# A change to a kernel

A Trainium2 kernel in raw Bass. Each change is traced through the code before it is run; then its result is given, and at the end why.

## The inputs

From the reference program:

~~~python
D_MODEL = 2048
BATCH = 1
SEQ = 256
DEPTH = 1
MIX_WIDTH = D_MODEL
SSM_WIDTH = MIX_WIDTH // 2
ATTN_WIDTH = MIX_WIDTH - SSM_WIDTH
SSM_GROUP = 16
SSM_GROUPS = SSM_WIDTH // SSM_GROUP
SSM_STATE = 64
HEAD_DIM = 64
N_HEADS = ATTN_WIDTH // HEAD_DIM
Q_BLOCK = 128
D_FF = ((8 * D_MODEL // 3 + 255) // 256) * 256
N_MOD = 6
EPS = 1e-6
DT_MIN = 1e-3
DT_MAX = 1e-1
IN_COLS = SSM_WIDTH + 3 * ATTN_WIDTH
kernel_name = "hybrid_s5_stickbreaking_adaln_block"
_drawn_inputs = setup_inputs
def setup_inputs(seed: int = 0) -> dict:
    key = jax.random.key(seed)
    ks = jax.random.split(key, 24)
    f32 = jnp.float32
    nrm = lambda k, shape, s: (jax.random.normal(k, shape, f32) * s)
    x = jax.random.normal(ks[0], (BATCH, SEQ, D_MODEL), f32)
    c = jax.random.normal(ks[1], (BATCH, D_MODEL), f32)
    w_ada = nrm(ks[2], (DEPTH, D_MODEL, N_MOD * D_MODEL), D_MODEL ** -0.5)
    b_ada = nrm(ks[3], (DEPTH, N_MOD * D_MODEL), 0.01)
    g_mix = 1.0 + nrm(ks[4], (DEPTH, D_MODEL), 0.02)
    w_in = nrm(ks[5], (DEPTH, D_MODEL, IN_COLS), D_MODEL ** -0.5)
    a_re = -0.5 + nrm(ks[6], (DEPTH, SSM_GROUPS, SSM_STATE), 0.01)
    a_im = (math.pi * jnp.arange(SSM_STATE, dtype=f32))[None, None, :] + nrm(ks[7], (DEPTH, SSM_GROUPS, SSM_STATE), 0.01)
    log_dt = jax.random.uniform(ks[8], (DEPTH, SSM_GROUPS), f32, math.log(DT_MIN), math.log(DT_MAX))
    b_re = nrm(ks[9], (DEPTH, SSM_GROUPS, SSM_STATE, SSM_GROUP), (2 * SSM_GROUP) ** -0.5)
    b_im = nrm(ks[10], (DEPTH, SSM_GROUPS, SSM_STATE, SSM_GROUP), (2 * SSM_GROUP) ** -0.5)
    c_re = nrm(ks[11], (DEPTH, SSM_GROUPS, SSM_GROUP, SSM_STATE), SSM_STATE ** -0.5)
    c_im = nrm(ks[12], (DEPTH, SSM_GROUPS, SSM_GROUP, SSM_STATE), SSM_STATE ** -0.5)
    d_skip = nrm(ks[13], (DEPTH, SSM_GROUPS, SSM_GROUP), 1.0)
    w_glu = nrm(ks[14], (DEPTH, SSM_WIDTH, SSM_WIDTH), SSM_WIDTH ** -0.5)
    q_gain = 1.0 + nrm(ks[15], (DEPTH, HEAD_DIM), 0.02)
    k_gain = 1.0 + nrm(ks[16], (DEPTH, HEAD_DIM), 0.02)
    g_ssm_out = 1.0 + nrm(ks[17], (DEPTH, SSM_WIDTH), 0.02)
    g_attn_out = 1.0 + nrm(ks[18], (DEPTH, ATTN_WIDTH), 0.02)
    w_out = nrm(ks[19], (DEPTH, MIX_WIDTH, D_MODEL), MIX_WIDTH ** -0.5)
    g_ffn = 1.0 + nrm(ks[20], (DEPTH, D_MODEL), 0.02)
    w_gate = nrm(ks[21], (DEPTH, D_MODEL, D_FF), D_MODEL ** -0.5)
    w_up = nrm(ks[22], (DEPTH, D_MODEL, D_FF), D_MODEL ** -0.5)
    w_down = nrm(ks[23], (DEPTH, D_FF, D_MODEL), D_FF ** -0.5)
    return {"x": x, "c": c, "w_ada": w_ada, "b_ada": b_ada, "g_mix": g_mix, "w_in": w_in,
            "a_re": a_re, "a_im": a_im, "log_dt": log_dt, "b_re": b_re, "b_im": b_im,
            "c_re": c_re, "c_im": c_im, "d_skip": d_skip, "w_glu": w_glu,
            "q_gain": q_gain, "k_gain": k_gain, "g_ssm_out": g_ssm_out, "g_attn_out": g_attn_out,
            "w_out": w_out, "g_ffn": g_ffn, "w_gate": w_gate, "w_up": w_up, "w_down": w_down}
def setup_inputs(seed=0):
    import zlib
    import numpy as np
    out = dict(_drawn_inputs(seed))
    spreads = {}
    factors = {'b_ada': 3.413,
     'g_mix': 5.591,
     'a_re': 8.0,
     'q_gain': 8.0,
     'k_gain': 8.0,
     'g_ssm_out': 7.675,
     'g_attn_out': 7.515,
     'g_ffn': 4.33}
    for name, (base, spread) in spreads.items():
        noise = np.random.default_rng([zlib.crc32(name.encode()), seed]).standard_normal(out[name].shape)
        drawn = base * np.exp(spread * noise) if base else spread * noise
        out[name] = __import__('jax').numpy.asarray(drawn.astype(out[name].dtype))
    for name, factor in factors.items():
        out[name] = (out[name] * factor).astype(out[name].dtype)
    return out
~~~

## The kernel

This version passes the check below. Parts that the changes do not touch are left out, as marked.

~~~python
import math
from contextlib import ExitStack
import numpy as np
import concourse.bass as bass
from concourse import mybir
P = 128
D = 2048
T = 256
KD = D // P
SW = 1024
KS = SW // P
GROUPS, GH, NS = 64, 16, 64
ST = GROUPS * NS // P
DH = 64
FF = 5632
KF = FF // P
NMOD = 6 * D
EPS = 1e-6
TC = 128
NC = T // TC
CK, CW = 2, 512
RAW, SPL, ADA = 8, 4, 4
FB = CW // P
IN_B, IN_C = 4 * SW // CW, KD // CK
GLU_B, GLU_C = SW // CW, KS // CK
OUT_B, OUT_C = D // CW, KD // CK
UP_B, UP_C = 2 * FF // CW, KD // CK
DN_B, DN_C = D // CW, KF // CK
# ... lines 29 to 32 left out
ALL_C = DN_C0 + DN_B * DN_C
# ... lines 34 to 37 left out
ADA_G = NMOD // CW
ADA_C = KD // CK
ADA_IN0 = 2 * D // CW
ADA_MID0 = ADA_IN0 + IN_B
ADA_UP0 = ADA_MID0 + 4
def build(nc, a):
    f32, f32r, bf16, i32 = mybir.dt.float32, mybir.dt.float32r, mybir.dt.bfloat16, mybir.dt.int32
    ALU, ACT, AX = mybir.AluOpType, mybir.ActivationFunctionType, mybir.AxisListType
    ds = bass.ds
    def chunks(w):
        return w.rearrange("(c t p) n -> c p t n", t=CK, p=P)
# ... lines 49 to 52 left out
    with ctx:
        def sb(name, shape, dt=f32):
            return ctx.enter_context(nc.sbuf_tensor(name, shape, dt))
        def sem(name):
            return ctx.enter_context(nc.semaphore(name))
        raw = sb("raw", [P, RAW, CK, CW])
        hi = sb("hi", [P, SPL, CK, CW], f32r)
        lo = sb("lo", [P, SPL, CK, CW], f32r)
        resid = sb("resid", [P, KD, T])
        xs_at = (nc.sbuf_base + 31) // 32 * 32
        xs = sb("xs", [P, KD, 2 * T], f32r)
        ar_at = (nc.sbuf_base + 31) // 32 * 32
# ... lines 65 to 72 left out
        vec1 = sb("vec1", [P, P])
        vec2 = sb("vec2", [P, 106])
        mods = sb("mods", [P, NMOD // P])
        a_mix = sb("a_mix", [P, KD])
        a_ffn = sb("a_ffn", [P, KD])
        cs = sb("cs", [P, KD])
# ... lines 79 to 82 left out
        def over(name, base, at, shape, dt=f32):
            return nc.alloc_sbuf_tensor_at(name, shape, dt, offset=base + 4 * at)
        tabs = over("tabs", ar_at, 0, [P, 2, ST, TC])
        uqkv = over("uqkv", ar_at, 8192, [P, 32, T])
        b_bar = over("b_bar", ar_at, 16384, [P, 2, ST, GH])
        ada_acc = over("ada_acc", ar_at, 17408, [P, 2, CW])
        ada_raw = over("ada_raw", ar_at, 18432, [P, ADA, CK, CW])
        x_tok = over("x_tok", ar_at, 8192, [P, 2, D])
        x_n = over("x_n", ar_at, 8192, [P, KD, T])
        b_raw = over("b_raw", ar_at, 12288, [P, 2, ST, GH])
        rows = over("rows", ar_at, 13312, [P, 2, P])
        ldt = over("ldt", ar_at, 13568, [P, GROUPS])
        tiny = over("tiny", ar_at, 13632, [P, 24, ST])
        tiny_i = over("tiny_i", ar_at, 14400, [P, ST], i32)
        nrm = over("nrm", ar_at, 14432, [P, T])
        sqx = over("sqx", ar_at, 14720, [P, 2, 2, T])
        ptmp = over("ptmp", xs_at, 0, [P, 2, ST, TC // 2])
        ptiny = over("ptiny", xs_at, 4096, [P, 3, ST])
        btmp = over("btmp", xs_at, 4224, [P, 2, ST, GH])
        c_raw = over("c_raw", xs_at, 0, [P, KS, 2, NS])
        bx = over("bx", xs_at, 1024, [P, 2, 4, 2, GH])
        cx = over("cx", xs_at, 1280, [P, 2, 2, NS])
# ... lines 105 to 125 left out
        acc = ctx.enter_context(nc.psum_tensor("acc", [P, 8, 512], f32))
        def ps(bank, lo_=0, n=512):
            return acc[:, bank, lo_:lo_ + n]
        rows_in, x_in, b_in, c_in, out_done = sem("rows_in"), sem("x_in"), sem("b_in"), sem("c_in"), sem("out_done")
        raw_full = [sem(f"raw_full{s}") for s in range(RAW)]
        ada_full = [sem(f"ada_full{s}") for s in range(ADA)]
        hi_ready, lo_ready = sem("hi_ready"), sem("lo_ready")
        chunk_done = sem("chunk_done")
        acc_ready = sem("acc_ready")
        acc_free = sem("acc_free")
        ada_mac, ada_sum, mod_ready = sem("ada_mac"), sem("ada_sum"), sem("mod_ready")
        cols_ready = sem("cols_ready")
        dve_const = sem("dve_const")
        rows_t, vec_ready, cs_ready, lam_ready = sem("rows_t"), sem("vec_ready"), sem("cs_ready"), sem("lam_ready")
        dve_chain, pool_chain, act_chain = sem("dve_chain"), sem("pool_chain"), sem("act_chain")
        tab_ready, bbar_ready = sem("tab_ready"), sem("bbar_ready")
        xt_ps, xt_ready, sqx_ready, ssx_ready = sem("xt_ps"), sem("xt_ready"), sem("sqx_ready"), sem("ssx_ready")
        sqx_used, rx_ready = sem("sqx_used"), sem("rx_ready")
        xf_ready, xhi_ready, xlo_ready = sem("xf_ready"), sem("xhi_ready"), sem("xlo_ready")
# ... lines 145 to 164 left out
        def store(eng, b):
            for i in range(2):
                eng.wait_ge(ot_ready, 2 * b + i + 3)
                eng.dma_start(a["out"][i * P:(i + 1) * P, b * CW:(b + 1) * CW], out_s[:, b % 2, i, :]).then_inc(out_done, 16)
        @block.sync
        def _(sp_):
            def weights(first_chunk, k, slot, src, cols):
                sp_.dma_start(raw[:, slot, :, cols[0]:cols[1]], src).then_inc(raw_full[slot], 16)
            def ada_chunk(chunk, c, s, group, wait=True):
                if wait:
                    sp_.wait_ge(ada_mac, CK * (chunk - ADA) + CK)
                sp_.dma_start(ada_raw[:, s, :, :], w_ada[c, :, :, ds(group * CW, CW)]).then_inc(ada_full[s], 16)
            def row(i, at, n, src):
                sp_.dma_start(rows[at:at + n, i, :], src).then_inc(rows_in, 16)
            row(0, 0, 96, a["b_ada"].rearrange("(r c) -> r c", c=P))
            row(0, 96, 16, a["c"].rearrange("(r c) -> r c", c=P))
# ... lines 181 to 190 left out
                              ).then_inc(rows_in, 16)
            sp_.dma_start(ldt[:, :], a["log_dt"].rearrange("(o n) -> o n", o=1).to_broadcast([P, GROUPS])
                          ).then_inc(rows_in, 16)
            for c in range(ADA_C):
                ada_chunk(c, c, c % ADA, 0, wait=c >= ADA)
            for i in range(2):
                sp_.dma_start(x_tok[:, i, :], a["x"][i * P:(i + 1) * P, :]).then_inc(x_in, 16)
            for i, name in enumerate(("b_re", "b_im")):
                sp_.dma_start(b_raw[:, i, :, :], a[name].rearrange("(t g) n h -> (g n) t h", g=2)).then_inc(b_in, 16)
            with sp_.Fori(1, ADA_IN0) as g:
                for c in range(ADA_C):
                    ada_chunk(g * ADA_C + c, c, c % ADA, g)
            for c in range(IN_C):
                sp_.dma_start(raw[:, c, :, :], w_in[c, :, :, 0:CW]).then_inc(raw_full[c], 16)
                ada_chunk(ADA_IN0 * ADA_C + c, c, c % ADA, ADA_IN0)
            with sp_.Fori(1, IN_B) as b:
                for c in range(IN_C):
                    sp_.wait_ge(lo_ready, b * IN_C + c - RAW + 1)
                    sp_.dma_start(raw[:, c, :, :], w_in[c, :, :, ds(b * CW, CW)]).then_inc(raw_full[c], 16)
                    ada_chunk((b + ADA_IN0) * ADA_C + c, c, c % ADA, b + ADA_IN0)
            for c in range(GLU_B * GLU_C):
                sp_.wait_ge(lo_ready, GLU_C0 + c - RAW + 1)
                sp_.dma_start(raw[:, c % RAW, :, :],
                              w_glu[c % GLU_C, :, :, (c // GLU_C) * CW:(c // GLU_C + 1) * CW]).then_inc(raw_full[c % RAW], 16)
            sp_.wait_ge(chunk_done, SPL + GLU_C0)
            for i, name in enumerate(("c_re", "c_im")):
                sp_.dma_start(c_raw[:, :, i, :], a[name].rearrange("(f g) h n -> (g h) f n", f=KS)).then_inc(c_in, 16)
            with sp_.Fori(0, 4) as g:
                for c in range(ADA_C):
                    ada_chunk((g + ADA_MID0) * ADA_C + c, c, c % ADA, g + ADA_MID0)
            for n in range(OUT_B * OUT_C):
                b, c = divmod(n, OUT_C)
                sp_.wait_ge(lo_ready, OUT_C0 + n - RAW + 1)
                sp_.dma_start(raw[:, c, :, :], w_out[(c + KS // CK) % OUT_C, :, :, b * CW:(b + 1) * CW]).then_inc(raw_full[c], 16)
            def up_block(b):
                for c in range(UP_C):
                    sp_.wait_ge(lo_ready, b * UP_C + (UP_C0 + c - RAW + 1))
                    for w, cols in ((w_gate, (0, 256)), (w_up, (256, 512))):
                        sp_.dma_start(raw[:, c, :, cols[0]:cols[1]], w[c, :, :, ds(b * 256, 256)]).then_inc(raw_full[c], 16)
            with sp_.Fori(0, 4) as g:
                for half in range(2):
                    up_block(g * 2 + half)
                    for c in range(ADA_C // 2 * half, ADA_C // 2 * (half + 1)):
                        ada_chunk((g + ADA_UP0) * ADA_C + c, c, c % ADA, g + ADA_UP0)
            with sp_.Fori(8, UP_B) as b:
                up_block(b)
            for b in range(DN_B):
# ... lines 238 to 246 left out
        def _(pool):
            n = [0]
            def link(ins):
                n[0] += 1
                ins.then_inc(pool_chain, 1)
                pool.wait_ge(pool_chain, n[0])
# ... lines 253 to 274 left out
                link(g.memset(eps[:, i:i + 1], v))
            g.memset(eps[:, 4:5], 1.5).then_inc(cols_ready, 1)
            pool.wait_ge(lam_ready, 1)
            cosp, sinp = tabs[:, 0, :, :], tabs[:, 1, :, :]
            def unit(j):
                c_, s_ = cosp[:, :, j], sinp[:, :, j]
                t0, t1 = ptiny[:, 0, :], ptiny[:, 1, :]
                link(g.tensor_tensor(t0, c_, c_, ALU.mult))
                link(g.tensor_tensor(t1, s_, s_, ALU.mult))
                link(g.tensor_tensor(t0, t0, t1, ALU.add))
                link(g.tensor_scalar(t0, t0, -0.5, 1.5, ALU.mult, ALU.add))
                link(g.tensor_tensor(c_, c_, t0, ALU.mult))
                link(g.tensor_tensor(s_, s_, t0, ALU.mult))
            link(g.tensor_copy(cosp[:, :, 0], tiny[:, 0, :]))
            link(g.tensor_copy(sinp[:, :, 0], tiny[:, 1, :]))
            unit(0)
            w = 1
            while w < TC:
                def col(x):
                    return x[:, :, w - 1:w].to_broadcast([P, ST, w])
                p0, p1 = ptmp[:, 0, :, 0:w], ptmp[:, 1, :, 0:w]
                c0, s0, c1, s1 = cosp[:, :, 0:w], sinp[:, :, 0:w], cosp[:, :, w:2 * w], sinp[:, :, w:2 * w]
                link(g.tensor_tensor(p0, c0, col(cosp), ALU.mult))
                link(g.tensor_tensor(p1, s0, col(sinp), ALU.mult))
                link(g.tensor_tensor(c1, p0, p1, ALU.subtract))
                link(g.tensor_tensor(p0, c0, col(sinp), ALU.mult))
                link(g.tensor_tensor(p1, s0, col(cosp), ALU.mult))
                link(g.tensor_tensor(s1, p0, p1, ALU.add))
                w *= 2
                unit(w - 1)
            g.tensor_copy(ptiny[:, 2, :], ptiny[:, 0, :]).then_inc(tab_ready, 1)
            pool.wait_ge(b_in, 32)
            f_re = tiny[:, 2, :].unsqueeze(2).to_broadcast([P, ST, GH])
            f_im = tiny[:, 3, :].unsqueeze(2).to_broadcast([P, ST, GH])
            b0, b1 = btmp[:, 0, :, :], btmp[:, 1, :, :]
            link(g.tensor_tensor(b0, b_raw[:, 0, :, :], f_re, ALU.mult))
            link(g.tensor_tensor(b1, b_raw[:, 1, :, :], f_im, ALU.mult))
            link(g.tensor_tensor(b_bar[:, 0, :, :], b0, b1, ALU.subtract))
            link(g.tensor_tensor(b0, b_raw[:, 1, :, :], f_re, ALU.mult))
            link(g.tensor_tensor(b1, b_raw[:, 0, :, :], f_im, ALU.mult))
            g.tensor_tensor(b_bar[:, 1, :, :], b0, b1, ALU.add).then_inc(bbar_ready, 1)
            def low(value, slot, s):
                pool.wait_ge(hi_ready, value + 1)
                g.tensor_tensor(lo[:, s, :, :], raw[:, slot, :, :], hi[:, s, :, :].bitcast(f32), ALU.subtract).then_inc(lo_ready, 1)
            with pool.Fori(0, IN_B) as b:
                for c in range(IN_C):
# ... lines 321 to 351 left out
        def _(act):
            s = nc.scalar
            n = [0]
            def link(ins):
                n[0] += 1
                ins.then_inc(act_chain, 1)
                act.wait_ge(act_chain, n[0])
            def high(value, c, full):
                act.wait_ge(raw_full[c], full)
                act.wait_ge(chunk_done, value + 1)
                s.activation(hi[:, c % SPL, :, :], raw[:, c, :, :], ACT.Copy).then_inc(hi_ready, 1)
# ... lines 363 to 428 left out
            def square(j, src):
                if j >= 1:
                    act.wait_ge(msq_used, j)
                s.activation(msq[:, :, :], src, ACT.Square).then_inc(msq_ready, 1)
# ... lines 433 to 463 left out
            UP_FULL = 16 * (UP_C0 // RAW)
            def hidden_silu(blk):
                act.wait_ge(acc_free, blk * FB + (FB + UP_B0 * FB + 2))
                s.activation(act_tmp[:, :, :], ps(4), ACT.Silu).then_inc(g_act, 1)
            def hidden_high(blk, tile):
                act.wait_ge(h_prod, blk + 1)
                act.wait_ge(cols_ready, 2)
                s.activation(hid[:, tile, 0:T], act_tmp[:, :, :], ACT.Copy).then_inc(hid_hi, 1)
# ... lines 472 to 482 left out
            DN_FULL = UP_FULL + 32 * UP_B
            def out_copy(b):
                for i in range(2):
                    act.wait_ge(ot_ps, 2 * b + i + 5)
                    if b >= 2:
                        act.wait_ge(out_done, 32 * (b - 1))
                    s.activation(out_s[:, b % 2, i, :], ps(6 + i), ACT.Copy).then_inc(ot_ready, 1)
# ... lines 490 to 497 left out
        def _(pe):
# ... lines 499 to 503 left out
            def chunk(value, c, rhs, blk=None, last=False):
                pe.wait_ge(lo_ready, value + 1)
                for f in range(FB):
                    if blk is not None:
                        pe.wait_ge(acc_free, blk * FB + f + 1)
                    for t in range(CK):
                        w_ = slice(f * P, (f + 1) * P)
                        mm(ps(f), hi[:, c % SPL, t, w_], rhs(t, 2 * T), start=blk is not None and t == 0, stop=False)
                        ins = mm(ps(f, 0, T), lo[:, c % SPL, t, w_], rhs(t, T), start=False, stop=last and t == CK - 1)
                    if last and f < FB - 1:
                        ins.then_inc(acc_ready, 1)
                ins.then_inc(chunk_done, 1)
            def of(src, kt):
                return lambda t, n: src[:, kt + t, 0:n]
            def mod_group(g, mid=0):
                pe.wait_ge(ada_mac, g * (CK * ADA_C) + CK * ADA_C)
                for j in range(FB):
                    for q in range(2):
                        ins = mm(ps(7, j, 1), ada_acc[:, q, j * P:(j + 1) * P], ones[:, 0:1], start=q == 0, stop=q == 1)
                ins.then_inc(ada_sum, 1)
            pe.wait_ge(cols_ready, 1)
            pe.wait_ge(rows_in, 16 * 12)
# ... lines 526 to 530 left out
            def x_squares(j):
                pe.wait_ge(sqx_ready, j + 1)
                for q in range(2):
                    ins = mm(ps(4, 0, T), ones[:, :], sqx[:, j % 2, q, :], start=j + q == 0, stop=j == KD // 2 - 1 and q == 1)
                ins.then_inc(ssx_ready if j == KD // 2 - 1 else sqx_used, 1)
# ... lines 536 to 542 left out
                ins.then_inc(xt_ps, 1)
                if j >= 2:
                    x_squares(j - 2)
            x_squares(KD // 2 - 2)
            x_squares(KD // 2 - 1)
            mod_group(0)
            with pe.Fori(1, ADA_IN0) as g:
                pe.wait_ge(mod_ready, g)
                mod_group(g)
            pe.wait_ge(xlo_ready, 4)
            with pe.Fori(0, IN_B) as b:
                for c in range(IN_C):
                    chunk(b * IN_C + c, c, of(xs, 2 * c), blk=b if c == 0 else None, last=c == IN_C - 1)
                pe.wait_ge(mod_ready, b + ADA_IN0)
                mod_group(b + ADA_IN0)
            pe.wait_ge(acc_free, FB + IN_B * FB)
            pe.wait_ge(tab_ready, 1)
            def bu(par, i, ft):
                pe.wait_ge(bu_used, ft * 4 + (i + 1))
                r = slice(32 * i, 32 * i + 32)
                for q in range(2):
                    ins = mm(ps(4 + i % 2, q * T, T), bc[r, par, q, :], u_st[r, par, :], start=q == 0, stop=True, skip_group_check=True)
                ins.then_inc(bu_ready, 1)
            def c_y(par, i, ft):
                pe.wait_ge(rem_ready, ft * 4 + (i + 1))
                for q in range(4):
                    ins = mm(acc[32 * i:32 * i + 32, 6, 0:T], bc[:, par, 2 + q // 2, 32 * i:32 * i + 32], rem[:, q, :],
                             start=q == 0, stop=q == 3)
                ins.then_inc(rem_used, 1)
# ... lines 572 to 581 left out
            def keep(h, ft):
                pe.wait_ge(sp_ready, ft * 2 + (h + 1))
                mm(ps(h, 0, 256), neg_tri[:, :], sp[:, 0:2, :], start=False, stop=False, skip_group_check=True)
                mm(ps(h, P, P), neg_ones[:, :], sp[:, 2, :], start=False, stop=False, skip_group_check=True)
                mm(ps(h, 256, P), neg_tri[:, :], sp[:, 2, :], start=False, stop=True, skip_group_check=True).then_inc(zs_ready, 1)
            def values(h, ft):
                hr = slice(DH * h, DH * h + DH)
                pe.wait_ge(w_ready, ft * 2 + (h + 3))
                mm(acc[hr, 3, 0:T], v_t[:, 0, hr], w_t[:, 0:2, :], start=True, stop=False)
                mm(acc[hr, 3, P:T], v_t[:, 1, hr], w_t[:, 2, :], start=False, stop=True).then_inc(av_ready, 1)
            pe.sem_inc(w_ready, 2)
            with pe.Fori(0, KS // 2) as pair:
                for par in range(2):
                    ft = pair * 2 + par
                    pe.wait_ge(bcx_ready, ft * 4 + 4)
                    for q in range(2):
                        nc.tensor.transpose(ps(2, q * P, P), bx[:, q, :, :, :].rearrange("p i g h -> p (i g h)"), ident[:, :])
                    for q in range(2):
# ... lines 600 to 623 left out
                    c_y(par, 3, ft)
                    keep(1, ft)
                    values(1, ft)
                pe.wait_ge(mod_ready, pair + ADA_MID0)
                mod_group(pair + ADA_MID0)
            def sum_sq(bank, j, j0):
                pe.wait_ge(msq_ready, j0 + j + 1)
                for q in range(2):
                    ins = mm(ps(bank, 0, T), ones[:, :], msq[:, q, :], start=j + q == 0, stop=j == 3 and q == 1)
                ins.then_inc(msq_used, 1)
# ... lines 634 to 657 left out
            def up_block(b):
                for c in range(UP_C):
                    chunk(b * UP_C + (UP_C0 + c), c, of(xs, 2 * c), blk=b + UP_B0 if c == 0 else None, last=c == UP_C - 1)
# ... lines 661 to 663 left out
            for c in range(UP_C):
                chunk(UP_C + UP_C0 + c, c, of(xs, 2 * c), blk=UP_B0 + 1 if c == 0 else None, last=c == UP_C - 1)
            pe.wait_ge(mod_ready, ADA_UP0)
            mod_group(ADA_UP0)
            with pe.Fori(1, 4) as g:
                up_block(g * 2)
                up_block(g * 2 + 1)
                pe.wait_ge(mod_ready, g + ADA_UP0)
                mod_group(g + ADA_UP0)
            with pe.Fori(8, UP_B) as b:
                up_block(b)
            def rows_out(b, par):
                pe.wait_ge(o_ready, b + 1)
                pe.wait_ge(ot_ready, b * 2 + 2)
                for i in range(2):
                    for f in range(FB):
                        ins = nc.tensor.transpose(ps(6 + i, f * P, P), h_out[:, par, f, i * P:(i + 1) * P], ident[:, :])
                    ins.then_inc(ot_ps, 1)
# ... lines 682 to 691 left out
        def _(dve):
            v = nc.vector
            n = [0]
            def link(ins):
                n[0] += 1
                ins.then_inc(dve_chain, 1)
                dve.wait_ge(dve_chain, n[0])
# ... lines 699 to 703 left out
            def ada_kt(chunk_, c, full, t, first):
                kt = CK * c + t
                if t == 0:
                    dve.wait_ge(ada_full[c % ADA], full)
                src, col, dst = ada_raw[:, c % ADA, t, :], cs[:, kt:kt + 1], ada_acc[:, kt % 2, :]
                if first:
                    v.tensor_scalar(dst, src, col, None, ALU.mult).then_inc(ada_mac, 1)
                else:
                    dve.wait_ge(ada_mac, chunk_ * CK + (t - 1))
                    v.scalar_tensor_tensor(dst, src, col, dst, ALU.mult, ALU.add).then_inc(ada_mac, 1)
            def ada_chunks(g, c0, c1):
                if c0 == 0 and not (isinstance(g, int) and g == 0):
                    dve.wait_ge(ada_sum, g)
                for c in range(c0, c1):
                    for t in range(CK):
                        ada_kt(g * ADA_C + c, c, g * (16 * ADA_C // ADA) + 16 * (c // ADA + 1), t, c == 0)
            def ada_mods(g):
                dve.wait_ge(ada_sum, g + 1)
                dve.wait_ge(cs_ready, 1)
                v.tensor_tensor(mods[:, ds(g * FB, FB)], vec1[:, ds(g * FB, FB)], ps(7, 0, FB), ALU.add).then_inc(mod_ready, 1)
            dve.wait_ge(vec_ready, 2)
            tn = [4]
            def new():
                tn[0] += 1
                assert tn[0] <= 24
                return tiny[:, tn[0] - 1, :]
            def ts(o, i_, s1, s2, o1, o2):
                link(v.tensor_scalar(o, i_, s1, s2, o1, o2))
            def tt(o, i0, i1, op):
                link(v.tensor_tensor(o, i0, i1, op))
            def stt(o, i0, s1, i1, o1, o2):
                link(v.scalar_tensor_tensor(o, i0, s1, i1, o1, o2))
            MAGIC = 12582912.0
# ... lines 737 to 803 left out
            def newton(r, scratch, total, e):
                link(v.scalar_tensor_tensor(scratch, total, e, r, ALU.add, ALU.mult))
                link(v.tensor_tensor(scratch, scratch, r, ALU.mult))
                link(v.tensor_scalar(scratch, scratch, -0.5, 1.5, ALU.mult, ALU.add))
                return v.tensor_tensor(r, r, scratch, ALU.mult)
            ada_chunks(0, 0, ADA_C)
            ada_mods(0)
            dve.wait_ge(rx_ready, 1)
            link(newton(rstd[:, :], nrm[:, :], ps(4, 0, T), D * EPS))
            dve.wait_ge(ssx_ready, 1)
            for j in range(4):
                link(v.tensor_tensor(x_n[:, 4 * j:4 * j + 4, :], resid[:, 4 * j:4 * j + 4, :],
                                     rstd[:, :].unsqueeze(1).to_broadcast([P, 4, T]), ALU.mult))
            with dve.Fori(1, ADA_IN0) as g:
                ada_chunks(g, 0, ADA_C)
                ada_mods(g)
            dve.wait_ge(mod_ready, ADA_IN0)
            def modulate(dst, gain, scale):
                link(v.tensor_scalar(dst, gain, math.sqrt(D), None, ALU.mult, ALU.bypass))
                link(v.scalar_tensor_tensor(dst, scale, 1.0, dst, ALU.add, ALU.mult))
            modulate(a_mix[:, :], vec1[:, 112:128], mods[:, KD:2 * KD])
            dve.wait_ge(bbar_ready, 1)
            for j in range(5):
                if j < 4:
                    for kt in range(4 * j, 4 * j + 4):
                        v.tensor_scalar(x_n[:, kt, :], x_n[:, kt, :], a_mix[:, kt:kt + 1], mods[:, kt:kt + 1],
                                        ALU.mult, ALU.add).then_inc(xf_ready if kt % 4 == 3 else dve_const, 1)
                if j:
                    dve.wait_ge(xhi_ready, j)
                    sl = slice(4 * j - 4, 4 * j)
                    v.tensor_tensor(xs[:, sl, T:2 * T], x_n[:, sl, :], xs[:, sl, 0:T].bitcast(f32), ALU.subtract).then_inc(xlo_ready, 1)
            def bank_wait(f, blk, end_chunk):
                if f < FB - 1:
                    dve.wait_ge(acc_ready, blk * (FB - 1) + (f + 1))
                else:
                    dve.wait_ge(chunk_done, end_chunk + SPL)
            def halves(bank):
                return ps(bank).rearrange("p (h t) -> p t h", h=2)
            with dve.Fori(0, IN_B) as b:
                ada_chunks(b + ADA_IN0, 0, ADA_C)
                for f in range(FB):
                    bank_wait(f, b, b * IN_C + IN_C)
                    dve.wait_ge(cs_ready, 1)
                    v.tensor_reduce(uqkv[:, ds(b * FB + f, 1), :].rearrange("p o t -> p (o t)"), halves(f), AX.X, ALU.add).then_inc(acc_free, 1)
                ada_mods(b + ADA_IN0)
# ... lines 849 to 852 left out
            NCH = 15
            def s5_tile(ft, i):
                tile = ft * 4 + i
                base = tile * NCH
                k = [0]
                def step(ins):
                    k[0] += 1
                    ins.then_inc(s5_chain, 1)
                def need(m):
                    dve.wait_ge(s5_chain, base + m)
                tb = [tabs[:, q, ds(tile, 1), :].rearrange("p o t -> p (o t)") for q in range(2)]
                cosb, nsinb = (x.unsqueeze(1).to_broadcast([P, NC, TC]) for x in tb)
                chunked = lambda ap: ap.rearrange("p (c t) -> p c t", c=NC)
                bre, bim = chunked(ps(4 + i % 2, 0, T)), chunked(ps(4 + i % 2, T, T))
                dm = [chunked(dem[:, q, :]) for q in range(4)]
                vre, vim = v_y[:, 0, :], v_y[:, 1, :]
                dve.wait_ge(bu_ready, tile + 1)
                step(v.tensor_tensor(dm[0], bre, cosb, ALU.mult))
                step(v.tensor_tensor(dm[1], bim, nsinb, ALU.mult))
                step(v.tensor_tensor(dm[2], bim, cosb, ALU.mult))
                v.tensor_tensor(dm[3], bre, nsinb, ALU.mult).then_inc(bu_used, 1)
                need(2)
                step(v.tensor_tensor(vre, dem[:, 0, :], dem[:, 1, :], ALU.subtract))
                dve.wait_ge(bu_used, tile + 3)
                step(v.tensor_tensor(vim, dem[:, 2, :], dem[:, 3, :], ALU.add))
                rr = decay[:, ds(tile, 1)].to_broadcast([P, TC])
                need(4)
                step(v.tensor_tensor_scan(vre[:, 0:TC], rr, vre[:, 0:TC], 0.0, ALU.mult, ALU.add))
                need(5)
                step(v.tensor_tensor_scan(vim[:, 0:TC], rr, vim[:, 0:TC], 0.0, ALU.mult, ALU.add))
                c128, s128 = tb[0][:, TC - 1:TC], tb[1][:, TC - 1:TC]
                lre, lim = vre[:, TC - 1:TC], vim[:, TC - 1:TC]
                need(6)
                step(v.tensor_scalar(carry[:, 1:2], lre, s128, None, ALU.mult, ALU.bypass))
                need(7)
                step(v.tensor_scalar(carry[:, 0:1], lim, s128, None, ALU.mult, ALU.bypass))
                need(8)
                step(v.scalar_tensor_tensor(carry[:, 3:4], lim, c128, carry[:, 1:2], ALU.mult, ALU.subtract))
                need(9)
                step(v.scalar_tensor_tensor(carry[:, 2:3], lre, c128, carry[:, 0:1], ALU.mult, ALU.add))
                need(10)
                step(v.tensor_tensor_scan(vim[:, TC:T], rr, vim[:, TC:T], carry[:, 3:4], ALU.mult, ALU.add))
                need(11)
                step(v.tensor_tensor_scan(vre[:, TC:T], rr, vre[:, TC:T], carry[:, 2:3], ALU.mult, ALU.add))
                dve.wait_ge(rem_used, tile + 1)
                yre, yim = chunked(vre), chunked(vim)
                rm = [chunked(rem[:, q, :]) for q in range(4)]
                need(12)
                step(v.tensor_tensor(rm[1], yim, nsinb, ALU.mult))
                step(v.tensor_tensor(rm[3], yim, cosb, ALU.mult))
                need(13)
                v.scalar_tensor_tensor(rm[2], yre, -1.0, nsinb, ALU.mult, ALU.mult)
                v.tensor_tensor(rm[0], yre, cosb, ALU.mult).then_inc(rem_ready, 1)
                assert k[0] == NCH, k
            dve.sem_inc(rem_used, 1)
            with dve.Fori(0, KS // 2) as pair:
                for par in range(2):
                    ft = pair * 2 + par
                    ada_chunks(pair + ADA_MID0, 4 * par, 4 * par + 4)
                    s5_tile(ft, 0)
                    dve.wait_ge(qr_ready, ft + 1)
                    v.scalar_tensor_tensor(qk_a[:, :, :], ps(3).rearrange("p (m t) -> p m t", m=2), DH * EPS, qk_r[:, :, :],
# ... lines 915 to 993 left out
            def hidden(b):
                end = b * UP_C + (UP_C0 + UP_C)
                blk = b + UP_B0
                for f in range(FB):
                    bank_wait(f, blk, end)
                    ins = v.tensor_reduce(ps(4 + f // 2, (f % 2) * T, T), halves(f), AX.X, ALU.add)
                    ins.then_inc(acc_free, 1)
                dve.wait_ge(g_act, b + 1)
                dve.wait_ge(acc_free, blk * FB + (FB + 4))
                v.tensor_tensor(act_tmp[:, :, :], ps(5).rearrange("p (m t) -> p m t", m=2), act_tmp[:, :, :], ALU.mult).then_inc(h_prod, 1)
                dve.wait_ge(hid_hi, b + 1)
                dve.wait_ge(cs_ready, 1)
                tl = ds(b * 2, 2)
                v.tensor_tensor(hid[:, tl, T:2 * T], act_tmp[:, :, :], hid[:, tl, 0:T].bitcast(f32), ALU.subtract).then_inc(hid_lo, 1)
            with dve.Fori(0, 4) as g:
                ada_chunks(g + ADA_UP0, 0, 4)
                hidden(g * 2)
                ada_chunks(g + ADA_UP0, 4, 8)
                hidden(g * 2 + 1)
                ada_mods(g + ADA_UP0)
            with dve.Fori(8, UP_B) as b:
# ... lines 1015 to 1027 left out
_VEC = ["c", "b_ada", "g_mix", "log_dt", "q_gain", "k_gain", "g_ssm_out", "g_attn_out", "g_ffn"]
_MAT = ["x", "w_ada", "w_in", "a_re", "a_im", "b_re", "b_im", "c_re", "c_im", "d_skip", "w_glu", "w_out",
        "w_gate", "w_up", "w_down"]
def kernel(**inputs):
# ... lines 1032 to 1037 left out
    for name in _VEC + _MAT:
# ... lines 1039 to 1041 left out
        args[name] = nc.dram_tensor(f"in_{name}", v.shape, _mybir.dt.from_np(v.dtype), kind="ExternalInput").ap()
    args["out"] = nc.dram_tensor("out_h", (T, D), _mybir.dt.float32, kind="ExternalOutput").ap()
# ... lines 1044 to 1047 left out
~~~

## The check

Each version is built for the chip and then run in the instruction-level simulator with its race detector on. The run must end, and the outputs must be finite and agree with the reference within bounds. A version can fail by a data race, a semaphore race, a deadlock, NaN or inf, wrong values, a read of memory that it has not written, or a refusal by the build. The simulator fills memory that was never written with NaN and refuses most reads of bytes that still belong to an earlier tile.

## Change 1, to the kernel above

~~~diff
--- before.py
+++ after.py
@@ -57,6 +57,7 @@
             return ctx.enter_context(nc.semaphore(name))
         raw = sb("raw", [P, RAW, CK, CW])
         hi = sb("hi", [P, SPL, CK, CW], f32r)
+        lo_at = (nc.sbuf_base + 31) // 32 * 32
         lo = sb("lo", [P, SPL, CK, CW], f32r)
         resid = sb("resid", [P, KD, T])
         xs_at = (nc.sbuf_base + 31) // 32 * 32
@@ -96,9 +97,10 @@
         tiny_i = over("tiny_i", ar_at, 14400, [P, ST], i32)
         nrm = over("nrm", ar_at, 14432, [P, T])
         sqx = over("sqx", ar_at, 14720, [P, 2, 2, T])
-        ptmp = over("ptmp", xs_at, 0, [P, 2, ST, TC // 2])
-        ptiny = over("ptiny", xs_at, 4096, [P, 3, ST])
-        btmp = over("btmp", xs_at, 4224, [P, 2, ST, GH])
+        ptiny = over("ptiny", ar_at, 15744, [P, 2, ST])
+        btmp = over("btmp", ar_at, 17408, [P, 2, ST, GH])
+        cos_tmp = over("cos_tmp", lo_at, 0, [P, 2, ST // 2, TC // 2])
+        sin_tmp = over("sin_tmp", lo_at, 2048, [P, 2, ST // 2, TC // 2])
         c_raw = over("c_raw", xs_at, 0, [P, KS, 2, NS])
         bx = over("bx", xs_at, 1024, [P, 2, 4, 2, GH])
         cx = over("cx", xs_at, 1280, [P, 2, 2, NS])
@@ -133,12 +135,13 @@
         chunk_done = sem("chunk_done")
         acc_ready = sem("acc_ready")
         acc_free = sem("acc_free")
-        ada_mac, ada_sum, mod_ready = sem("ada_mac"), sem("ada_sum"), sem("mod_ready")
+        ada_mac, ada_pe = sem("ada_mac"), sem("ada_pe")
+        ada_sum, mod_ready = sem("ada_sum"), sem("mod_ready")
         cols_ready = sem("cols_ready")
         dve_const = sem("dve_const")
         rows_t, vec_ready, cs_ready, lam_ready = sem("rows_t"), sem("vec_ready"), sem("cs_ready"), sem("lam_ready")
         dve_chain, pool_chain, act_chain = sem("dve_chain"), sem("pool_chain"), sem("act_chain")
-        tab_ready, bbar_ready = sem("tab_ready"), sem("bbar_ready")
+        cos_ready, sin_ready, tab_ready, bbar_ready = sem("cos_ready"), sem("sin_ready"), sem("tab_ready"), sem("bbar_ready")
         xt_ps, xt_ready, sqx_ready, ssx_ready = sem("xt_ps"), sem("xt_ready"), sem("sqx_ready"), sem("ssx_ready")
         sqx_used, rx_ready = sem("sqx_used"), sem("rx_ready")
         xf_ready, xhi_ready, xlo_ready = sem("xf_ready"), sem("xhi_ready"), sem("xlo_ready")
@@ -166,13 +169,18 @@
             for i in range(2):
                 eng.wait_ge(ot_ready, 2 * b + i + 3)
                 eng.dma_start(a["out"][i * P:(i + 1) * P, b * CW:(b + 1) * CW], out_s[:, b % 2, i, :]).then_inc(out_done, 16)
+        cosp, sinp = tabs[:, 0, :, :], tabs[:, 1, :, :]
+        DOUBLINGS = [2 ** k for k in range(TC.bit_length() - 1)]
         @block.sync
         def _(sp_):
             def weights(first_chunk, k, slot, src, cols):
                 sp_.dma_start(raw[:, slot, :, cols[0]:cols[1]], src).then_inc(raw_full[slot], 16)
-            def ada_chunk(chunk, c, s, group, wait=True):
-                if wait:
-                    sp_.wait_ge(ada_mac, CK * (chunk - ADA) + CK)
+            def ada_chunk(c, group, vector_chunks=None, tensor_chunks=None):
+                s = c % ADA
+                if vector_chunks is not None:
+                    sp_.wait_ge(ada_mac, CK * vector_chunks)
+                if tensor_chunks is not None:
+                    sp_.wait_ge(ada_pe, tensor_chunks)
                 sp_.dma_start(ada_raw[:, s, :, :], w_ada[c, :, :, ds(group * CW, CW)]).then_inc(ada_full[s], 16)
             def row(i, at, n, src):
                 sp_.dma_start(rows[at:at + n, i, :], src).then_inc(rows_in, 16)
@@ -191,23 +199,24 @@
                               ).then_inc(rows_in, 16)
             sp_.dma_start(ldt[:, :], a["log_dt"].rearrange("(o n) -> o n", o=1).to_broadcast([P, GROUPS])
                           ).then_inc(rows_in, 16)
-            for c in range(ADA_C):
-                ada_chunk(c, c, c % ADA, 0, wait=c >= ADA)
             for i in range(2):
                 sp_.dma_start(x_tok[:, i, :], a["x"][i * P:(i + 1) * P, :]).then_inc(x_in, 16)
+            for c in range(ADA_C):
+                ada_chunk(c, 0, tensor_chunks=c - ADA + 1 if c >= ADA else None)
             for i, name in enumerate(("b_re", "b_im")):
                 sp_.dma_start(b_raw[:, i, :, :], a[name].rearrange("(t g) n h -> (g n) t h", g=2)).then_inc(b_in, 16)
             with sp_.Fori(1, ADA_IN0) as g:
                 for c in range(ADA_C):
-                    ada_chunk(g * ADA_C + c, c, c % ADA, g)
+                    ada_chunk(c, g, tensor_chunks=g * ADA_C + (c - ADA + 1))
             for c in range(IN_C):
                 sp_.dma_start(raw[:, c, :, :], w_in[c, :, :, 0:CW]).then_inc(raw_full[c], 16)
-                ada_chunk(ADA_IN0 * ADA_C + c, c, c % ADA, ADA_IN0)
+            for c in range(ADA_C):
+                ada_chunk(c, ADA_IN0, vector_chunks=c - ADA + 1 if c >= ADA else None, tensor_chunks=ADA_IN0 * ADA_C)
             with sp_.Fori(1, IN_B) as b:
                 for c in range(IN_C):
                     sp_.wait_ge(lo_ready, b * IN_C + c - RAW + 1)
                     sp_.dma_start(raw[:, c, :, :], w_in[c, :, :, ds(b * CW, CW)]).then_inc(raw_full[c], 16)
-                    ada_chunk((b + ADA_IN0) * ADA_C + c, c, c % ADA, b + ADA_IN0)
+                    ada_chunk(c, b + ADA_IN0, vector_chunks=b * ADA_C + (c - ADA + 1))
             for c in range(GLU_B * GLU_C):
                 sp_.wait_ge(lo_ready, GLU_C0 + c - RAW + 1)
                 sp_.dma_start(raw[:, c % RAW, :, :],
@@ -217,7 +226,7 @@
                 sp_.dma_start(c_raw[:, :, i, :], a[name].rearrange("(f g) h n -> (g h) f n", f=KS)).then_inc(c_in, 16)
             with sp_.Fori(0, 4) as g:
                 for c in range(ADA_C):
-                    ada_chunk((g + ADA_MID0) * ADA_C + c, c, c % ADA, g + ADA_MID0)
+                    ada_chunk(c, g + ADA_MID0, IN_B * ADA_C, g * ADA_C + (ADA_IN0 * ADA_C + c - ADA + 1))
             for n in range(OUT_B * OUT_C):
                 b, c = divmod(n, OUT_C)
                 sp_.wait_ge(lo_ready, OUT_C0 + n - RAW + 1)
@@ -231,7 +240,7 @@
                 for half in range(2):
                     up_block(g * 2 + half)
                     for c in range(ADA_C // 2 * half, ADA_C // 2 * (half + 1)):
-                        ada_chunk((g + ADA_UP0) * ADA_C + c, c, c % ADA, g + ADA_UP0)
+                        ada_chunk(c, g + ADA_UP0, g * ADA_C + (IN_B * ADA_C + c - ADA + 1), (ADA_IN0 + 4) * ADA_C)
             with sp_.Fori(8, UP_B) as b:
                 up_block(b)
             for b in range(DN_B):
@@ -275,7 +284,6 @@
                 link(g.memset(eps[:, i:i + 1], v))
             g.memset(eps[:, 4:5], 1.5).then_inc(cols_ready, 1)
             pool.wait_ge(lam_ready, 1)
-            cosp, sinp = tabs[:, 0, :, :], tabs[:, 1, :, :]
             def unit(j):
                 c_, s_ = cosp[:, :, j], sinp[:, :, j]
                 t0, t1 = ptiny[:, 0, :], ptiny[:, 1, :]
@@ -288,31 +296,18 @@
             link(g.tensor_copy(cosp[:, :, 0], tiny[:, 0, :]))
             link(g.tensor_copy(sinp[:, :, 0], tiny[:, 1, :]))
             unit(0)
-            w = 1
-            while w < TC:
-                def col(x):
-                    return x[:, :, w - 1:w].to_broadcast([P, ST, w])
-                p0, p1 = ptmp[:, 0, :, 0:w], ptmp[:, 1, :, 0:w]
-                c0, s0, c1, s1 = cosp[:, :, 0:w], sinp[:, :, 0:w], cosp[:, :, w:2 * w], sinp[:, :, w:2 * w]
-                link(g.tensor_tensor(p0, c0, col(cosp), ALU.mult))
-                link(g.tensor_tensor(p1, s0, col(sinp), ALU.mult))
-                link(g.tensor_tensor(c1, p0, p1, ALU.subtract))
-                link(g.tensor_tensor(p0, c0, col(sinp), ALU.mult))
-                link(g.tensor_tensor(p1, s0, col(cosp), ALU.mult))
-                link(g.tensor_tensor(s1, p0, p1, ALU.add))
-                w *= 2
-                unit(w - 1)
-            g.tensor_copy(ptiny[:, 2, :], ptiny[:, 0, :]).then_inc(tab_ready, 1)
-            pool.wait_ge(b_in, 32)
-            f_re = tiny[:, 2, :].unsqueeze(2).to_broadcast([P, ST, GH])
-            f_im = tiny[:, 3, :].unsqueeze(2).to_broadcast([P, ST, GH])
-            b0, b1 = btmp[:, 0, :, :], btmp[:, 1, :, :]
-            link(g.tensor_tensor(b0, b_raw[:, 0, :, :], f_re, ALU.mult))
-            link(g.tensor_tensor(b1, b_raw[:, 1, :, :], f_im, ALU.mult))
-            link(g.tensor_tensor(b_bar[:, 0, :, :], b0, b1, ALU.subtract))
-            link(g.tensor_tensor(b0, b_raw[:, 1, :, :], f_re, ALU.mult))
-            link(g.tensor_tensor(b1, b_raw[:, 0, :, :], f_im, ALU.mult))
-            g.tensor_tensor(b_bar[:, 1, :, :], b0, b1, ALU.add).then_inc(bbar_ready, 1)
+            for k, w in enumerate(DOUBLINGS):
+                pool.sem_inc(cos_ready, 1)
+                for h in range(2):
+                    hs = slice(ST // 2 * h, ST // 2 * (h + 1))
+                    cn, sn = (x[:, hs, w - 1:w].to_broadcast([P, ST // 2, w]) for x in (cosp, sinp))
+                    p0, p1 = cos_tmp[:, 0, :, 0:w], cos_tmp[:, 1, :, 0:w]
+                    link(g.tensor_tensor(p0, cosp[:, hs, 0:w], cn, ALU.mult))
+                    link(g.tensor_tensor(p1, sinp[:, hs, 0:w], sn, ALU.mult))
+                    link(g.tensor_tensor(cosp[:, hs, w:2 * w], p0, p1, ALU.subtract))
+                pool.wait_ge(sin_ready, 2 * (k + 1))
+                unit(2 * w - 1)
+            pool.sem_inc(tab_ready, 1)
             def low(value, slot, s):
                 pool.wait_ge(hi_ready, value + 1)
                 g.tensor_tensor(lo[:, s, :, :], raw[:, slot, :, :], hi[:, s, :, :].bitcast(f32), ALU.subtract).then_inc(lo_ready, 1)
@@ -515,8 +510,15 @@
                 ins.then_inc(chunk_done, 1)
             def of(src, kt):
                 return lambda t, n: src[:, kt + t, 0:n]
-            def mod_group(g, mid=0):
-                pe.wait_ge(ada_mac, g * (CK * ADA_C) + CK * ADA_C)
+            def ada_direct(g, c, col, first=False):
+                pe.wait_ge(ada_full[c % ADA], g * (16 * ADA_C // ADA) + 16 * (c // ADA + 1))
+                for t in range(CK):
+                    for j in range(FB):
+                        ins = mm(acc[:, 7, ds(col + j, 1)], ada_raw[:, c % ADA, t, j * P:(j + 1) * P], cs[:, CK * c + t:CK * c + t + 1],
+                                 start=first and t + j == 0, stop=c == ADA_C - 1 and t == CK - 1, skip_group_check=True)
+                ins.then_inc(ada_pe, 1)
+            def mod_group(g, vector_group):
+                pe.wait_ge(ada_mac, vector_group * (CK * ADA_C) + CK * ADA_C)
                 for j in range(FB):
                     for q in range(2):
                         ins = mm(ps(7, j, 1), ada_acc[:, q, j * P:(j + 1) * P], ones[:, 0:1], start=q == 0, stop=q == 1)
@@ -543,18 +545,22 @@
                 ins.then_inc(xt_ps, 1)
                 if j >= 2:
                     x_squares(j - 2)
+                if j == 0:
+                    pe.wait_ge(cs_ready, 1)
+                ada_direct(0, j, 0, first=j == 0)
             x_squares(KD // 2 - 2)
             x_squares(KD // 2 - 1)
-            mod_group(0)
             with pe.Fori(1, ADA_IN0) as g:
-                pe.wait_ge(mod_ready, g)
-                mod_group(g)
+                for c in range(ADA_C):
+                    ada_direct(g, c, g * FB)
+            pe.wait_ge(ada_pe, ADA_IN0 * ADA_C)
+            pe.sem_inc(ada_sum, ADA_IN0)
             pe.wait_ge(xlo_ready, 4)
             with pe.Fori(0, IN_B) as b:
                 for c in range(IN_C):
                     chunk(b * IN_C + c, c, of(xs, 2 * c), blk=b if c == 0 else None, last=c == IN_C - 1)
                 pe.wait_ge(mod_ready, b + ADA_IN0)
-                mod_group(b + ADA_IN0)
+                mod_group(b + ADA_IN0, b)
             pe.wait_ge(acc_free, FB + IN_B * FB)
             pe.wait_ge(tab_ready, 1)
             def bu(par, i, ft):
@@ -593,6 +599,13 @@
             with pe.Fori(0, KS // 2) as pair:
                 for par in range(2):
                     ft = pair * 2 + par
+                    if par == 0:
+                        pe.wait_ge(mod_ready, pair + ADA_MID0)
+                    for c in range(4 * par, 4 * par + 4):
+                        ada_direct(pair + ADA_MID0, c, 0, first=c == 0)
+                    if par == 1:
+                        pe.wait_ge(ada_pe, pair * ADA_C + (ADA_IN0 * ADA_C + ADA_C))
+                        pe.sem_inc(ada_sum, 1)
                     pe.wait_ge(bcx_ready, ft * 4 + 4)
                     for q in range(2):
                         nc.tensor.transpose(ps(2, q * P, P), bx[:, q, :, :, :].rearrange("p i g h -> p (i g h)"), ident[:, :])
@@ -624,8 +637,6 @@
                     c_y(par, 3, ft)
                     keep(1, ft)
                     values(1, ft)
-                pe.wait_ge(mod_ready, pair + ADA_MID0)
-                mod_group(pair + ADA_MID0)
             def sum_sq(bank, j, j0):
                 pe.wait_ge(msq_ready, j0 + j + 1)
                 for q in range(2):
@@ -664,12 +675,12 @@
             for c in range(UP_C):
                 chunk(UP_C + UP_C0 + c, c, of(xs, 2 * c), blk=UP_B0 + 1 if c == 0 else None, last=c == UP_C - 1)
             pe.wait_ge(mod_ready, ADA_UP0)
-            mod_group(ADA_UP0)
+            mod_group(ADA_UP0, IN_B)
             with pe.Fori(1, 4) as g:
                 up_block(g * 2)
                 up_block(g * 2 + 1)
                 pe.wait_ge(mod_ready, g + ADA_UP0)
-                mod_group(g + ADA_UP0)
+                mod_group(g + ADA_UP0, g + IN_B)
             with pe.Fori(8, UP_B) as b:
                 up_block(b)
             def rows_out(b, par):
@@ -711,12 +722,12 @@
                 else:
                     dve.wait_ge(ada_mac, chunk_ * CK + (t - 1))
                     v.scalar_tensor_tensor(dst, src, col, dst, ALU.mult, ALU.add).then_inc(ada_mac, 1)
-            def ada_chunks(g, c0, c1):
-                if c0 == 0 and not (isinstance(g, int) and g == 0):
+            def ada_chunks(g, vector_group, c0, c1):
+                if c0 == 0:
                     dve.wait_ge(ada_sum, g)
                 for c in range(c0, c1):
                     for t in range(CK):
-                        ada_kt(g * ADA_C + c, c, g * (16 * ADA_C // ADA) + 16 * (c // ADA + 1), t, c == 0)
+                        ada_kt(vector_group * ADA_C + c, c, g * (16 * ADA_C // ADA) + 16 * (c // ADA + 1), t, c == 0)
             def ada_mods(g):
                 dve.wait_ge(ada_sum, g + 1)
                 dve.wait_ge(cs_ready, 1)
@@ -806,23 +817,30 @@
                 link(v.tensor_tensor(scratch, scratch, r, ALU.mult))
                 link(v.tensor_scalar(scratch, scratch, -0.5, 1.5, ALU.mult, ALU.add))
                 return v.tensor_tensor(r, r, scratch, ALU.mult)
-            ada_chunks(0, 0, ADA_C)
-            ada_mods(0)
             dve.wait_ge(rx_ready, 1)
             link(newton(rstd[:, :], nrm[:, :], ps(4, 0, T), D * EPS))
             dve.wait_ge(ssx_ready, 1)
             for j in range(4):
                 link(v.tensor_tensor(x_n[:, 4 * j:4 * j + 4, :], resid[:, 4 * j:4 * j + 4, :],
                                      rstd[:, :].unsqueeze(1).to_broadcast([P, 4, T]), ALU.mult))
-            with dve.Fori(1, ADA_IN0) as g:
-                ada_chunks(g, 0, ADA_C)
-                ada_mods(g)
-            dve.wait_ge(mod_ready, ADA_IN0)
+            for k, w in enumerate(DOUBLINGS):
+                dve.wait_ge(cos_ready, k + 1)
+                for h in range(2):
+                    hs = slice(ST // 2 * h, ST // 2 * (h + 1))
+                    cn, sn = (x[:, hs, w - 1:w].to_broadcast([P, ST // 2, w]) for x in (cosp, sinp))
+                    p0, p1 = sin_tmp[:, 0, :, 0:w], sin_tmp[:, 1, :, 0:w]
+                    if k + h:
+                        dve.wait_ge(sin_ready, 2 * k + h)
+                    link(v.tensor_tensor(p0, cosp[:, hs, 0:w], sn, ALU.mult))
+                    link(v.tensor_tensor(p1, sinp[:, hs, 0:w], cn, ALU.mult))
+                    v.tensor_tensor(sinp[:, hs, w:2 * w], p0, p1, ALU.add).then_inc(sin_ready, 1)
+            dve.wait_ge(ada_sum, ADA_IN0)
+            link(v.tensor_tensor(mods[:, 0:ADA_IN0 * FB], vec1[:, 0:ADA_IN0 * FB], ps(7, 0, ADA_IN0 * FB), ALU.add))
+            dve.sem_inc(mod_ready, ADA_IN0)
             def modulate(dst, gain, scale):
                 link(v.tensor_scalar(dst, gain, math.sqrt(D), None, ALU.mult, ALU.bypass))
                 link(v.scalar_tensor_tensor(dst, scale, 1.0, dst, ALU.add, ALU.mult))
             modulate(a_mix[:, :], vec1[:, 112:128], mods[:, KD:2 * KD])
-            dve.wait_ge(bbar_ready, 1)
             for j in range(5):
                 if j < 4:
                     for kt in range(4 * j, 4 * j + 4):
@@ -832,6 +850,17 @@
                     dve.wait_ge(xhi_ready, j)
                     sl = slice(4 * j - 4, 4 * j)
                     v.tensor_tensor(xs[:, sl, T:2 * T], x_n[:, sl, :], xs[:, sl, 0:T].bitcast(f32), ALU.subtract).then_inc(xlo_ready, 1)
+            dve.wait_ge(b_in, 32)
+            f_re = tiny[:, 2, :].unsqueeze(2).to_broadcast([P, ST, GH])
+            f_im = tiny[:, 3, :].unsqueeze(2).to_broadcast([P, ST, GH])
+            b0, b1 = btmp[:, 0, :, :], btmp[:, 1, :, :]
+            link(v.tensor_tensor(b0, b_raw[:, 0, :, :], f_re, ALU.mult))
+            link(v.tensor_tensor(b1, b_raw[:, 1, :, :], f_im, ALU.mult))
+            link(v.tensor_tensor(b_bar[:, 0, :, :], b0, b1, ALU.subtract))
+            link(v.tensor_tensor(b0, b_raw[:, 1, :, :], f_re, ALU.mult))
+            link(v.tensor_tensor(b1, b_raw[:, 0, :, :], f_im, ALU.mult))
+            v.tensor_tensor(b_bar[:, 1, :, :], b0, b1, ALU.add).then_inc(bbar_ready, 1)
+            dve.wait_ge(bbar_ready, 1)
             def bank_wait(f, blk, end_chunk):
                 if f < FB - 1:
                     dve.wait_ge(acc_ready, blk * (FB - 1) + (f + 1))
@@ -840,7 +869,7 @@
             def halves(bank):
                 return ps(bank).rearrange("p (h t) -> p t h", h=2)
             with dve.Fori(0, IN_B) as b:
-                ada_chunks(b + ADA_IN0, 0, ADA_C)
+                ada_chunks(b + ADA_IN0, b, 0, ADA_C)
                 for f in range(FB):
                     bank_wait(f, b, b * IN_C + IN_C)
                     dve.wait_ge(cs_ready, 1)
@@ -908,7 +937,6 @@
             with dve.Fori(0, KS // 2) as pair:
                 for par in range(2):
                     ft = pair * 2 + par
-                    ada_chunks(pair + ADA_MID0, 4 * par, 4 * par + 4)
                     s5_tile(ft, 0)
                     dve.wait_ge(qr_ready, ft + 1)
                     v.scalar_tensor_tensor(qk_a[:, :, :], ps(3).rearrange("p (m t) -> p m t", m=2), DH * EPS, qk_r[:, :, :],
@@ -1006,9 +1034,9 @@
                 tl = ds(b * 2, 2)
                 v.tensor_tensor(hid[:, tl, T:2 * T], act_tmp[:, :, :], hid[:, tl, 0:T].bitcast(f32), ALU.subtract).then_inc(hid_lo, 1)
             with dve.Fori(0, 4) as g:
-                ada_chunks(g + ADA_UP0, 0, 4)
+                ada_chunks(g + ADA_UP0, g + IN_B, 0, 4)
                 hidden(g * 2)
-                ada_chunks(g + ADA_UP0, 4, 8)
+                ada_chunks(g + ADA_UP0, g + IN_B, 4, 8)
                 hidden(g * 2 + 1)
                 ada_mods(g + ADA_UP0)
             with dve.Fori(8, UP_B) as b:
~~~

### Trace

**1. Hunks.**
- Buffers: `lo_at` is added. `ptiny` moves to ar 15744 with 2 rows, `btmp` to ar 17408, and `cos_tmp`/`sin_tmp` are laid over `lo`. `ptmp` goes.
- Semaphores: `ada_pe`, `cos_ready`, `sin_ready` are added.
- Sync: `ada_chunk` waits on `ada_mac` and/or `ada_pe`. `x_tok` loads before ada group 0, and the first `raw` loads all precede group 8.
- Pool: cosine half of the doublings only; the b_bar work is removed.
- PE: `ada_direct` (bank 7) handles groups 0–7 and 16–19. `mod_group` takes a vector group.
- DVE: sine half, one wide `mods` add, b_bar, and a renumbered `ada_chunks`.

**2. Do the overlays collide?** ST = 32.
- `ptiny` has 64 words, 15744–15808. `sqx` ends at 14720+1024 = 15744 and `b_bar` starts at 16384.
- `uqkv` tile 29 (15616–15872) covers `ptiny`. It is written at b=7, f=1, after PE chunks that needed `lo_ready`. Pool makes `lo_ready` only after its linked `unit(127)`, so that is ordered.
- `btmp` is 1024 words, 17408–18432, exactly `ada_acc`. The first `ada_acc` write is in DVE's IN_B loop, after `dve.wait_ge(bbar_ready, 1)`, whose increment is on the last `btmp` reader. PE reads `ada_acc` only after `ada_mac`.
- `cos_tmp` is 2·16·64 = 2048 words and `sin_tmp` is the next 2048. `lo` is 4·2·512 = 4096, so both fit. Pool's `low` writes `lo` after `pool.wait_ge(sin_ready, 14)`, past the last `sin_tmp` reader, and after its own links.

**3. Can the two doubling halves overtake each other?**
- k=0, w=1: Pool finishes linked `unit(0)`, then `pool.sem_inc(cos_ready, 1)`. Every link waits for completion, so this sequencer increment follows landed data. DVE waits 1, reads columns 0 and writes `sinp` column 1. Pool writes `cosp` column 1.
- `unit(1)` comes after `sin_ready` ≥ 2, so DVE has finished reading and writing.
- k=3, w=8: DVE waits `cos_ready` 4, then `sin_ready` 6 for h=0 and 7 for h=1. That protects `sin_tmp` from being overwritten under the previous add.
- k=6, w=64: columns 64–127 are written, and `sin_ready` reaches 14. `unit(127)`, then `tab_ready`.
- The formulas are the removed ones: c·c−s·s for cosine, c·sin+s·cos for sine. `ptiny[:, 2, :]` is no longer named. Pool's operands are all SBUF, as GpSimd requires.

**4. Does dropping the early `bbar_ready` wait free something too soon?** That wait stood before ACT's writes to `xs`, where `ptmp` and the old `btmp` lay. Neither lies in `xs` now. DVE reads `tiny` and `b_raw` itself, after `b_in` ≥ 32. Those bytes are next overwritten by its own `uqkv` writes after the bbar wait. Closed.

**5. `ada_direct` arithmetic.** Chunk c, half t multiplies `ada_raw[:, c%4, t, 128 cols]` by `cs[:, 2c+t]`, the same kt as `ada_kt`. K=128, M=128, N=1, fp32 in SBUF, output in PSUM: the shape `mod_group` already has. Columns g·4+j run 0–31 for g=0..7, one bank.

Only the first matmul of group 0 has `start`. By the Trainium skill's PSUM page it clears the written-bits of the whole bank on the quadrants written, so each later column is overwritten at t=0, c=0 and added to afterwards. At g=5, c=0, columns 20–23 still have clear bits; no other printed start touches bank 7 meanwhile. At g=7, c=7, t=1 the sums end. NaN left in PSUM is never added to.

**6. Slot reuse and counts.** `ada_pe` rises by one per chunk, on the chunk's last matmul; the skill's TensorE page says matmuls complete in program order.
- g=0, c=4 waits 1, the old user of slot 0. g=3, c=2 waits 23; it is chunk 26 replacing 22. g=7, c=7 waits 60, replacing chunk 59.
- Group 8: `ada_pe` ≥ 64, and for c=4..7 `ada_mac` ≥ 2..8. DVE's threshold on `ada_full[0]` is 8·32+16 = 272: sixteen DMAs before it plus one.
- Loop b=7, c=7: vector 60, replacing 59.
- Mid g=0, c=0: mac ≥ 128 and pe ≥ 61. c=4: pe ≥ 65. g=3, c=7: 92.
- Up g=0, c=0: pe ≥ 96, mac ≥ 122. g=1, c=0: mac ≥ 138, i.e. chunk 68 used. Each slot has one DMA in flight.

**7. `ada_sum` and `mod_ready`.** PE waits `ada_pe` ≥ 64 before `pe.sem_inc(ada_sum, ADA_IN0)`, so the increment stands for completed matmuls, not dispatched ones. DVE then reads `ps(7, 0, 32)`, links, and adds 8 to `mod_ready`. PE's `mod_group(8, 0)` waits `mod_ready` ≥ 8 and `ada_mac` ≥ 16.

At b=7 they reach 16. PE's mid part waits `mod_ready` ≥ 16+pair before restarting bank 7, so the sequencer increment cannot mix with an outstanding matmul increment. Pair 0 waits `ada_pe` ≥ 72, pair 3 waits 96; `ada_sum` reaches 20. `ada_chunks(20, 8, ...)` waits 20 and `mod_group(20, 8)` waits `ada_mac` ≥ 144, which is 128+16. The `ada_kt` wait at chunk 64, c=0 is skipped as first; at chunk 65, t=0 it is 129, the last writer of the same half.

**8. Deadlock at the start?** Sync stops at group 0, c=4 until PE has consumed chunk 0. PE needs `x_in` (issued earlier now) and `cs_ready`. The maker of `cs_ready` is in left-out lines. It needs `c`, whose rows are loaded earlier still. Whether it stands behind all the x copies cannot be seen, and nothing printed puts it there. DVE waits for `cos_ready`, which needs `lam_ready`, also in unseen lines. `b_raw` loads after group 0 and is wanted only much later.

Sync at group 8, c=4 waits for DVE's IN_B loop. That needs the `raw` loads of b=0, which now all precede it. No cycle.

**9. Does bank 7 have another user between halves of a mid group?** A mid sum now stays open from par 0 to par 1. Printed users in that loop are banks 0–6. Lines 572–581 and 600–623 are out, as are the x transposes' banks. In the earlier code `ada_mods` read bank 7 while PE could run into the next pair, with `mod_ready` waited only at the pair's end. That suggests a reserved bank without proving it. `ada_mods(pair + ADA_MID0)` is also unseen; the diff does not remove it.

**10. Remaining.** `btmp` and `ada_acc` on DVE are program ordered with the needed wait. `DOUBLINGS`, `cosp`, `sinp` are defined before the engine functions. `mods[:, 16:32]` is written and linked before `modulate`. The inputs of the DVE instructions added here start at partition 0.

**11. Weighing.** No printed line leads to a failure. The riskiest new access is the long accumulation in bank 7: it is closed by `first=` on one matmul only, by `pe.wait_ge(ada_pe, ...)` before each increment, and by the `mod_ready` waits before restarts. The leftover doubt is in unseen bank uses and in where `cs_ready` is made. The forecast is a pass.

Verdict before the run: it passes the check (chance of passing: 76 in 100).

### Result

The version passed the check.

## Why change 1 passed

A near version failed with a data race:

~~~text
PsumBankConflict: PSUM bank conflict (core 0): DVE READ(acc) and the earlier PE WRITE(acc) both use PSUM bank 7, partitions 0-31, and nothing orders them: the earlier instruction is PE instruction #562 and engine DVE is only synchronized with PE instructions through #530.
Prior Instruction I-2655 :  PE Matmult out=[dt.float32@acc_set:R[PE_tmp_2584][[4096, 128], [1, 1]]] in=[dt.float32@cs_set+15:[[16, 128], [1, 1]], dt.float32@ada_raw_53_set+3968:[[4096, 128], [1, 128]]] start_tensor_calc=False stop_tensor_calc=True tile_size=(128, 128) tile_position=(0, 0)  update:S[ada_pe]++1
[cut]
~~~

From that version to this one:

~~~diff
--- before.py
+++ after.py
@@ -554,4 +554,5 @@
                 for c in range(ADA_C):
                     ada_direct(g, c, g * FB)
+            pe.wait_ge(ada_pe, ADA_IN0 * ADA_C)
             pe.sem_inc(ada_sum, ADA_IN0)
             pe.wait_ge(xlo_ready, 4)
@@ -604,4 +605,5 @@
                         ada_direct(pair + ADA_MID0, c, 0, first=c == 0)
                     if par == 1:
+                        pe.wait_ge(ada_pe, pair * ADA_C + (ADA_IN0 * ADA_C + ADA_C))
                         pe.sem_inc(ada_sum, 1)
                     pe.wait_ge(bcx_ready, ft * 4 + 4)
~~~

The easiest place to break was the handover of bank 7 from PE to DVE after `ada_direct`. Previously `mod_group` put the `ada_sum` increment on its last matmul. Here the groups are announced by a bare `pe.sem_inc(ada_sum, ADA_IN0)`.

The rule is on the Trainium skill's PSUM page: an increment on a sequencer-only instruction can fire while a matmul is in flight; one attached to the matmul fires on its completion. The message fits this: nothing orders a DVE read of `acc` with PE #562, DVE being synchronized only through #530.

That matmul updates `ada_pe` and reads `cs` at 15 and `ada_raw` at 3968 (slot 3, t=1, j=3). It is therefore the last matmul of chunk c=7. Its register-held output column points to `ada_direct(g, c, g * FB)`. The reader is likely `ps(7, 0, ADA_IN0 * FB)` in the wide `mods` add.

`pe.wait_ge(ada_pe, ADA_IN0 * ADA_C)` keeps it right: 8·8 = 64 chunk increments, each on a completing matmul, precede the announcement.

The second added wait, 72 to 96 over the four pairs, makes the mid groups' `ada_sum` increment stand for completed matmuls too; a version lacking only that one was not run. The race run shows the checker objecting; for the chip the skill page states `PSUM_COLLISION`, not run here.

The trace in hindsight. The forecast was right. Step 7 decided it: the increment "stands for completed matmuls, not dispatched ones", exactly what the near version lacked. Its numbers recount: 64, then 72 to 96.

One false step. Step 8 says of the group 8, c=4 wait, "That needs the `raw` loads of b=0". The awaited `ada_mac` values, 2 to 8, come from the first four chunks of `ada_chunks(b + ADA_IN0, b, 0, ADA_C)`, which runs before any `bank_wait` of that trip; by the printed lines no `raw` load is needed. The conclusion of no cycle stands.

Step 8's `cs_ready` and `lam_ready`, and step 9's other bank 7 users and unseen `ada_mods`, rested on left-out lines. The pass settles these for the simulator.

To carry over. When a semaphore increment moves from the producing matmul to a separate sequencer increment, and the reader has no other wait that covers those matmuls, check that the same engine first drains, or passes a wait that covers every matmul the reader depends on, such as one on a semaphore attached to the last matmul or a later one, with a count covering them all.
